# A change to a kernel

A Trainium2 kernel in raw Bass. Each change is traced through the code before it is run; then its result is given, and at the end why.

## The inputs

From the reference program:

~~~python
D_MODEL = 1024
BATCH = 1
SEQ = 256
DEPTH = 2
N_BIAS_HEADS = 8
N_BUCKETS = 32
MAX_DISTANCE = 128
Q_BLOCK = 128
NEG = -1e30
EPS = 1e-6
N_HEADS_A = 8
HEAD_DIM_A = 64
MOBA_BLOCK = 256
MOBA_TOPK = 3
LRU_WIDTH = D_MODEL // 2
LRU_BLOCKS = 8
LRU_BLOCK = LRU_WIDTH // LRU_BLOCKS
CONV_WIDTH = 4
LRU_C = 8.0
N_HEADS_C = 8
HEAD_DIM_C = D_MODEL // N_HEADS_C
N_KV_GROUPS = 2
HEADS_PER_GROUP = N_HEADS_C // N_KV_GROUPS
CMP_LEN = 32
CMP_STRIDE = 16
CMP_HIDDEN = 256
SEL_BLOCK = 64
SEL_TOPK = 16
WINDOW = 512
SEL_FORCE = 1e4
D_FF = 4 * D_MODEL
N_EVEN = (DEPTH + 1) // 2
N_ODD = DEPTH // 2
AB_IN = 3 * N_HEADS_A * HEAD_DIM_A + 2 * LRU_WIDTH
AB_OUT = N_HEADS_A * HEAD_DIM_A + LRU_WIDTH
C_KV = N_KV_GROUPS * HEAD_DIM_C
C_IN = N_HEADS_C * HEAD_DIM_C + 6 * C_KV + 3 * N_HEADS_C
C_OUT = N_HEADS_C * HEAD_DIM_C
kernel_name = 'hybrid_moba_rglru_nsa_trunk'
~~~

The reference program's inputs, by name, type and shape:

~~~text
x: float32 [1, 256, 1024]
rel_bias: float32 [32, 8]
ab_w_in: float32 [1, 1024, 2560]
ab_conv_w: float32 [1, 4, 512]
ab_conv_b: float32 [1, 512]
ab_w_rg: float32 [1, 8, 64, 64]
ab_b_rg: float32 [1, 512]
ab_w_ig: float32 [1, 8, 64, 64]
ab_b_ig: float32 [1, 512]
ab_lru_lambda: float32 [1, 512]
ab_w_out: float32 [1, 1024, 1024]
c_w_in: float32 [1, 1024, 2584]
c_cmp_pos_k: float32 [1, 32, 128]
c_cmp_pos_v: float32 [1, 32, 128]
c_cmp_k_w1: float32 [1, 4096, 256]
c_cmp_k_w2: float32 [1, 256, 128]
c_cmp_v_w1: float32 [1, 4096, 256]
c_cmp_v_w2: float32 [1, 256, 128]
c_w_out: float32 [1, 1024, 1024]
norm_mix_pre: float32 [2, 1024]
norm_mix_post: float32 [2, 1024]
norm_mlp_pre: float32 [2, 1024]
norm_mlp_post: float32 [2, 1024]
w_up: float32 [2, 1024, 4096]
w_down: float32 [2, 4096, 1024]
~~~

## The kernel

This version passes the check below. Parts that the changes do not touch are left out, as marked.

~~~python
import math
from contextlib import ExitStack
import numpy as np
import concourse.bass as bass
from concourse import mybir
F32 = mybir.dt.float32
F32R = mybir.dt.float32r
ALU = mybir.AluOpType
ACT = mybir.ActivationFunctionType
AX = mybir.AxisListType
P = 128
T = 256
TT = T // P
D = 1024
KT = D // P
FF = 4096
HEADS = 8
EPS = 1e-6
MASKED = 1e30
CHUNK = 2048
RING = 4
LEAD = 2
W = 512
CT = W // P
TAPS = 4
LRU_C = 8.0
DH_A = 64
DH_C = 128
GROUPS = 2
PER_GROUP = HEADS // GROUPS
CMP_LEN = 32
CMP_STRIDE = 16
NC = (T - CMP_LEN) // CMP_STRIDE + 1
CMP_HIDDEN = 256
NPAD = 32
BUCKETS = 32
XR, Q0, K0, V0, GR, OUT0 = 0, 2, 4, 6, 8, 10
MLP0 = 14
MLP_CHUNKS = 32
Q1 = MLP0 + MLP_CHUNKS
KS, VS, KW, VW, KC, VC = range(Q1 + 4, Q1 + 10)
CMPK, CMPV, OUT1 = Q1 + 10, Q1 + 14, Q1 + 18
MLP1 = OUT1 + 4
CHUNKS = MLP1 + MLP_CHUNKS
# ... lines 45 to 48 left out
JOBS = 3 * HEADS
def unit_of(chunk, half):
    return (2 * chunk if chunk < MLP0 else UNIT_Q1 + 2 * (chunk - Q1)) + half
LAST_OF_BRANCH = {1: MLP0 - 1, 2: Q1 - 1, 3: MLP1 - 1, 4: CHUNKS - 1}
def sq_of(u):
    return u - UNIT_MLP0 if u < UNIT_Q1 else MLP_CHUNKS + u - UNIT_MLP1
def cmp_keys(i):
    return ((i + 1) * P - CMP_LEN) // CMP_STRIDE + 1
# ... lines 57 to 67 left out
KCMP_STEP = 1 + next(s for s, units in FILL1.items() if (CMPK + 3, 1) in units)
def trunk(nc, x_in, w_stream, gains, lru_vec, lru_gate, rel_bias, bias_select, ident_in, gate_w,
          cmp_pos, cmp_w2, out):
    with ExitStack() as ctx:
        def sb(name, shape, dt=F32):
            return ctx.enter_context(nc.sbuf_tensor(name, shape, dt))
        def sem(name):
            return ctx.enter_context(nc.semaphore(name))
# ... lines 76 to 79 left out
        tok = sb("tok", [P, TT, D])
        t_hi = sb("t_hi", [P, KT, T], F32R)
        t_lo = sb("t_lo", [P, KT, T], F32R)
        gain = sb("gain", [P, 2, D])
# ... lines 84 to 91 left out
        def xc_tile(t):
            return xc[:, t // 2, (t % 2) * T:(t % 2 + 1) * T]
        def pairs(buf):
            return buf[:, :, :].rearrange("p (a b) t -> p a (b t)", a=2)
# ... lines 96 to 98 left out
        relu, square = rg[:, 0:2, :], rg[:, 2:4, :]
# ... lines 100 to 105 left out
        h_hi, h_lo = (f[:, :, :].rearrange("p w n -> p (w n)")[:, 0:4 * T].rearrange("p (s t) -> p s t", s=4)
                      for f in (flat_hi, flat_lo))
        sneg = sb("sneg", [P, 2, 3 * P])
        prob = sb("prob", [P, 2, 3 * P])
        pT = sb("pT", [P, 2, 3 * P])
        cpT = sneg[:, :, 0:T].rearrange("p i (g t) -> p i g t", g=GROUPS)
        cs = prob[:, :, 0:HEADS * 16].rearrange("p i (h n) -> p i h n", h=HEADS)
# ... lines 113 to 115 left out
        stat = sb("stat", [P, 32])
        lvec = sb("lvec", [P, CT, 8])
        sp = sb("sp", [P, 6, CT])
        ident = sb("ident", [P, P])
        table = sb("table", [BUCKETS + 1, HEADS])
        select = decay[0:BUCKETS + 1, 0:2, :].rearrange("p a t -> p (a t)")[:, 0:3 * P - 1]
        ext = mixb[0:HEADS, 0:2, :].rearrange("p a t -> p (a t)")[:, 0:3 * P - 1]
# ... lines 123 to 133 left out
        acc = ctx.enter_context(nc.psum_tensor("acc", [P, 4, 512], F32))
        wk = [ctx.enter_context(nc.psum_tensor(f"wk{i}", [P, 512], F32)) for i in range(4)]
        ext_dram = nc.dram_tensor("bias_rows", [HEADS, P, 3 * P - 1], F32, kind="Internal").ap()
        landed = [sem(f"landed{i}") for i in range(RING)]
        hi_ready, lo_ready = sem("hi_ready"), sem("lo_ready")
        half_done = sem("half_done")
        x_landed = [sem("x_landed0"), sem("x_landed1")]
# ... lines 141 to 145 left out
        ext_done, ext_read = sem("ext_done"), sem("ext_read")
        unit_done, unit_read = sem("unit_done"), sem("unit_read")
        post_sq, post_std, x_ready = sem("post_sq"), sem("post_std"), sem("x_ready")
        pre_sq, pre_std, xn_ready = sem("pre_sq"), sem("pre_std"), sem("xn_ready")
        xT_done, tT_hi, tT_ready = sem("xT_done"), sem("tT_hi"), sem("tT_ready")
        relu_ready, squared, h_ready = sem("relu_ready"), sem("squared"), sem("h_ready")
# ... lines 152 to 162 left out
        oc_ready = sem("oc_ready")
        oT_done, oT_hi, oT_ready = sem("oT_done"), sem("oT_hi"), sem("oT_ready")
        dve_step = sem("dve_step")
        def job(k):
            if k < JOBS0:
                return k, DH_A, (k % 2) * DH_A, k // 2, k // 2, k * DH_A
            branch, head = divmod(k - JOBS0, HEADS)
            g = head // PER_GROUP
            return head, DH_C, 0, head, GROUPS * branch + g, (GROUPS * branch + g) * DH_C
        block = ctx.enter_context(nc.Block())
        @block.sync
        def _(eng):
            for i in range(TT):
                eng.dma_start(x[:, i, :], x_in[i * P:(i + 1) * P, :]).then_inc(x_landed[i], 16)
            eng.dma_start(ident[:, :], ident_in).then_inc(small_landed, 16)
            for c in range(RING):
                eng.dma_start(raw[:, c, :], w_stream[c]).then_inc(landed[c], 16)
            with eng.Fori(0, CHUNKS // RING - 1) as j:
                for c in range(RING):
                    eng.wait_ge(lo_ready, j * RING + (c + 1))
                    eng.dma_start(raw[:, c, :], w_stream[bass.ds(j * RING + (RING + c), 1)]
                                  .rearrange("o p f -> (o p) f")).then_inc(landed[c], 16)
            for i in range(TT):
                eng.wait_ge(x_ready, 3 * TT + i + 1)
                eng.dma_start(out[i * P:(i + 1) * P, :], x[:, i, :]).then_inc(out_stored, 16)
            eng.wait_ge(out_stored, 16 * TT)
        @block.gpsimd
        def _(eng):
            def load_gain(which, row):
                eng.dma_start(gain[:, which, :], bass.AP(gains.tensor, row * D, [[0, P], [1, D]]))\
                   .then_inc(gain_landed[which], 16)
            load_gain(1, 0)
            eng.memset(table[:, :], 1.0).then_inc(table_one, 1)
            eng.wait_ge(table_one, 1)
            eng.dma_start(table[0:BUCKETS, :], rel_bias).then_inc(table_landed, 16)
            eng.dma_start(select, bias_select).then_inc(table_landed, 16)
            eng.dma_start(lvec[:, :, :], lru_vec).then_inc(lru_landed, 16)
            eng.dma_start(lgate, lru_gate).then_inc(lru_landed, 16)
            eng.memset(xr[:, :, 0:TAPS - 1], 0.0).then_inc(cleared, 1)
            eng.wait_ge(ext_read, 1)
            eng.dma_start(ext_dram, bass.AP(ext.tensor, ext.offset, [list(ext.ap[0]), [0, P], list(ext.ap[1])]))\
               .then_inc(ext_stored, 16)
            eng.wait_ge(ext_stored, 16)
            rows = 3 * P - 1
            for at, m0, n in ((0, P, P), (P, 0, 2 * P)):
                eng.dma_start(toep[:, :, at:at + n],
                              bass.AP(ext_dram.tensor, m0 + P - 1, [[rows - 1, P], [P * rows, HEADS], [1, n]]))\
                   .then_inc(toep_landed, 16)
            load_gain(0, 1)
            eng.wait_ge(ob_ready, 1)
            eng.dma_start(gw, gate_w).then_inc(nsa_landed, 16)
            eng.dma_start(pos, cmp_pos).then_inc(nsa_landed, 16)
            eng.dma_start(w2, cmp_w2).then_inc(nsa_landed, 16)
            for b in range(1, 4):
                eng.wait_ge(xn_ready, TT * b)
                load_gain(1, 2 * b)
                eng.wait_ge(x_ready, TT * b)
                load_gain(0, 2 * b + 1)
        @block.scalar
        def _(eng):
            def hi(c, load, used):
                eng.wait_ge(landed[c], load)
                if used is not None:
                    eng.wait_ge(half_done, used)
                nc.scalar.activation(w_hi[:, c, :], raw[:, c, :], ACT.Copy).then_inc(hi_ready, 1)
            def split(n):
                if n < CHUNKS:
                    hi(n % RING, 16 * (n // RING + 1), 2 * (n - RING + 1) if n >= RING else None)
            def norms(b, post, pre):
                if post:
                    for i in range(TT):
                        k = TT * (b - 1) + i
                        eng.wait_ge(half_done, 2 * LAST_OF_BRANCH[b] + i + 1)
                        nc.scalar.activation(tok[:, i, :], acc[:, 2 * i:2 * i + 2, :], ACT.Square,
                                             accum_out=stat[:, k:k + 1]).then_inc(post_sq, 1)
                        eng.wait_ge(post_sq, k + 1)
                        nc.scalar.activation(stat[:, 8 + k:9 + k], stat[:, k:k + 1], ACT.Sqrt,
                                             scale=1.0 / D, bias=EPS).then_inc(post_std, 1)
                if pre:
                    for i in range(TT):
                        k = TT * b + i
                        if b == 0:
                            eng.wait_ge(x_landed[i], 16)
                        else:
                            eng.wait_ge(x_ready, TT * (b - 1) + i + 1)
                        nc.scalar.activation(tok[:, i, :], x[:, i, :], ACT.Square,
                                             accum_out=stat[:, 16 + k:17 + k]).then_inc(pre_sq, 1)
                        eng.wait_ge(pre_sq, k + 1)
                        nc.scalar.activation(stat[:, 24 + k:25 + k], stat[:, 16 + k:17 + k], ACT.Sqrt,
                                             scale=1.0 / D, bias=EPS).then_inc(pre_std, 1)
                    for i in range(TT):
                        k = TT * b + i
                        for half in range(2):
                            eng.wait_ge(xT_done, 2 * k + half + 1)
                            nc.scalar.activation(
                                t_hi[:, 4 * half:4 * half + 4, i * P:(i + 1) * P],
                                wk[2 * (1 - i) + half][:, :].rearrange("p (k t) -> p k t", k=4),
                                ACT.Copy).then_inc(tT_hi, 1)
            def evacuate(c, half):
                u = unit_of(c, half)
                src = wk[half][:, 0:T]
                func, scale = ACT.Copy, 1.0
                if c < Q0:
                    dst = xr[:, 2 * c + half, TAPS - 1:]
                    if u == 0:
                        eng.wait_ge(cleared, 1)
                elif c < K0:
                    dst, scale = qT[:, 2 * (c - Q0) + half, :], -DH_A ** -0.5
                elif c < V0:
                    dst = kT[:, 2 * (c - K0) + half, :]
                elif c < GR:
                    dst = v[:, half, T * (c - V0):T * (c - V0 + 1)]
                elif c < OUT0:
                    dst, func = mixb[:, 2 * (c - GR) + half, :], ACT.Gelu_apprx_tanh
                elif c < KS:
                    dst, scale = qT[:, 2 * (c - Q1) + half, :], -DH_C ** -0.5
                elif c in (KS, KW):
                    dst = kT[:, c - KS + half, :]
                elif c in (VS, VW):
                    dst = v[:, half, T * ((c - VS) // 2):T * ((c - VS) // 2 + 1)]
                else:
                    dst = cmp_in[:, 2 * (c - KC) + half, :]
                if c == GR and half == 0:
                    eng.wait_ge(lru_b, 1)
                eng.wait_ge(half_done, 2 * c + half + 1)
                nc.scalar.activation(dst, src, func, scale=scale).then_inc(unit_read, 1)
# ... lines 289 to 297 left out
            def mlp(first, unit0):
                def relus(c, u, j4=0):
                    for s in range(2):
                        eng.wait_ge(half_done, j4 * 2 + (2 * c + s + 1))
                        if sq_of(u) >= 2:
                            eng.wait_ge(squared, j4 + (sq_of(u) + s - 1))
                        nc.scalar.activation(relu[:, s, :], wk[s][:, 0:T], ACT.Relu).then_inc(unit_read, 1)
                split(first + LEAD)
                relus(first, unit0)
                with eng.Fori(0, 7) as j:
                    for c in range(4):
                        n = first + 1 + c + LEAD
                        hi(n % RING, j * 16 + 16 * (n // RING + 1), j * 8 + 2 * (n - RING + 1))
                        if c % 2 == 0:
                            relus(first + 1 + c, unit0 + 2 + c, j * 4)
                split(first + 29 + LEAD)
                relus(first + 29, unit0 + 30)
                split(first + 30 + LEAD)
                split(first + 31 + LEAD)
            def o_parts(groups):
                for g, (i, half, bank) in enumerate(groups):
                    n = g + (0 if len(groups) == 2 else 2)
                    eng.wait_ge(oT_done, n + 1)
                    nc.scalar.activation(t_hi[:, 4 * half:4 * half + 4, i * P:(i + 1) * P],
                                         wk[bank][:, :].rearrange("p (k t) -> p k t", k=4),
                                         ACT.Copy).then_inc(oT_hi, 1)
            norms(0, False, True)
            split(0)
            split(1)
            for c in range(XR, V0 + 1):
                split(c + LEAD)
                if c == Q0:
                    eng.wait_ge(sp_ready, 1)
# ... lines 331 to 366 left out
            o_parts(((0, 0, 2), (1, 0, 3)))
            for c in range(OUT0 + 2, MLP0):
                split(c + LEAD)
            norms(1, True, True)
            mlp(MLP0, UNIT_MLP0)
            norms(2, True, True)
            for c in range(Q1, KW):
                split(c + LEAD)
                for half in range(2):
# ... lines 376 to 380 left out
            for k in range(JOBS0, JOBS):
# ... lines 382 to 385 left out
                for c, half in FILL1.get(k, []):
                    if c < CMPK:
                        evacuate(c, half)
                    elif half == 1 and c in (CMPK + 3, CMPV + 3):
                        which = (c - CMPK) // 4
                        eng.wait_ge(half_done, 2 * c + 2)
                        nc.scalar.activation(hidden[0:GROUPS * NC, which, :], wk[which][0:GROUPS * NC, 0:CMP_HIDDEN],
                                             ACT.Gelu_apprx_tanh).then_inc(cmp_gelu, 1)
            for i in range(TT):
                n = cmp_keys(i)
                eng.wait_ge(cs_ready, i + 1)
                nc.scalar.activation(ce[:, i, :, 0:n], cs[:, i, :, 0:n], ACT.Exp, scale=-1.0).then_inc(ce_exp, 1)
            o_parts([(i, half, 2 * i + half) for i in range(TT) for half in range(2)])
            for c in range(OUT1, MLP1):
                split(c + LEAD)
            norms(3, True, True)
            mlp(MLP1, UNIT_MLP1)
            norms(4, True, False)
        @block.vector
        def _(eng):
            steps = [0]
            def link(ins):
                steps[0] += 1
                ins.then_inc(dve_step, 1)
                eng.wait_ge(dve_step, steps[0])
            def lo(c, n):
                eng.wait_ge(hi_ready, n + 1)
                nc.vector.tensor_tensor(w_lo[:, c, :], raw[:, c, :], w_hi[:, c, :].bitcast(F32),
                                        ALU.subtract).then_inc(lo_ready, 1)
            def split(n):
                if n < CHUNKS:
                    lo(n % RING, n)
            def scaled(i, k0, src, which):
                link(nc.vector.reciprocal(stat[:, k0:k0 + 1], stat[:, k0:k0 + 1]))
                return nc.vector.scalar_tensor_tensor(out=tok[:, i, :], in0=src, scalar=stat[:, k0:k0 + 1],
                                                      in1=gain[:, which, :], op0=ALU.mult, op1=ALU.mult)
            def norms(b, post, pre):
                if post:
                    eng.wait_ge(gain_landed[0], 16 * b)
                    for i in range(TT):
                        k = TT * (b - 1) + i
                        eng.wait_ge(post_std, k + 1)
                        link(scaled(i, 8 + k, acc[:, 2 * i:2 * i + 2, :].rearrange("p a n -> p (a n)"), 0))
                        nc.vector.tensor_tensor(x[:, i, :], x[:, i, :], tok[:, i, :], ALU.add)\
                          .then_inc(x_ready, 1)
                if pre:
                    eng.wait_ge(gain_landed[1], 16 * (b + 1))
                    for i in range(TT):
                        k = TT * b + i
                        eng.wait_ge(pre_std, k + 1)
                        scaled(i, 24 + k, x[:, i, :], 1).then_inc(xn_ready, 1)
                    for i in range(TT):
                        k = TT * b + i
                        for half in range(2):
                            eng.wait_ge(tT_hi, 2 * k + half + 1)
                            dst = slice(4 * half, 4 * half + 4), slice(i * P, (i + 1) * P)
                            nc.vector.tensor_tensor(
                                t_lo[:, dst[0], dst[1]],
                                wk[2 * (1 - i) + half][:, :].rearrange("p (k t) -> p k t", k=4),
                                t_hi[:, dst[0], dst[1]].bitcast(F32), ALU.subtract).then_inc(tT_ready, 1)
            def scores(k):
                head = job(k)[0]
                eng.wait_ge(scores_done, k + 1)
                if k >= 2:
                    eng.wait_ge(exp_done, k - 1)
                for i, (a, n) in enumerate(((0, P), (P, 2 * P))):
                    s = nc.vector.tensor_tensor_reduce(
                        out=sneg[:, k % 2, a:a + n], in0=wk[2 + k % 2][:, a:a + n],
                        in1=toep[:, head, a:a + n], scale=1.0, scalar=3.0e38, op0=ALU.add, op1=ALU.min,
                        accum_out=mneg[:, 2 * k + i:2 * k + i + 1])
                s.then_inc(sneg_ready, 1)
            def probs_out(k):
                eng.wait_ge(pT_done, k + 1)
                if k >= 2:
                    eng.wait_ge(pv_done, k - 1)
                nc.vector.tensor_copy(pT[:, k % 2, :], acc[:, k % 2, 0:3 * P]).then_inc(pT_ready, 1)
# ... lines 462 to 505 left out
            def mlp(first, unit0):
                split(first + LEAD)
                for s in range(2):
                    squares(s, s, unit0 + s + 1, sq_of(unit0 + s))
                with eng.Fori(0, 7) as j:
                    for c in range(4):
                        n = first + 1 + c + LEAD
                        lo(n % RING, j * 4 + n)
                        if c % 2 == 0:
                            for s in range(2):
                                u = unit0 + 2 + c + s
                                squares((2 + c + s) % 4, s, j * 4 + (u + 1), j * 4 + sq_of(u))
                split(first + 29 + LEAD)
                for s in range(2):
                    u = unit0 + 30 + s
                    squares(2 + s, s, u + 1, sq_of(u))
                split(first + 30 + LEAD)
                split(first + 31 + LEAD)
            def o_parts(groups):
                for g, (i, half, bank) in enumerate(groups):
                    n = g + (0 if len(groups) == 2 else 2)
                    eng.wait_ge(oT_hi, n + 1)
                    dst = slice(4 * half, 4 * half + 4), slice(i * P, (i + 1) * P)
                    nc.vector.tensor_tensor(t_lo[:, dst[0], dst[1]],
                                            wk[bank][:, :].rearrange("p (k t) -> p k t", k=4),
                                            t_hi[:, dst[0], dst[1]].bitcast(F32), ALU.subtract)\
                      .then_inc(oT_ready, 1)
            norms(0, False, True)
            split(0)
            split(1)
            for c in range(XR, V0 + 1):
                split(c + LEAD)
                if c == XR:
                    eng.wait_ge(ext_done, 1)
                    nc.vector.tensor_copy(ext, acc[0:HEADS, 0, 0:3 * P - 1]).then_inc(ext_read, 1)
                if c == XR + 1:
                    lam = lvec[:, :, 7]
                    eng.wait_ge(lru_landed, 32)
# ... lines 544 to 598 left out
            o_parts(((0, 0, 2), (1, 0, 3)))
            for c in range(OUT0 + 2, MLP0):
                split(c + LEAD)
            norms(1, True, True)
            mlp(MLP0, UNIT_MLP0)
            norms(2, True, True)
            eng.wait_ge(nsa_landed, 48)
            link(nc.vector.tensor_copy(gw_hi[:, :, :], gw))
            nc.vector.tensor_tensor(gw_lo[:, :, :], gw, gw_hi[:, :, :].bitcast(F32), ALU.subtract)\
# ... lines 608 to 697 left out
            o_parts([(i, half, 2 * i + half) for i in range(TT) for half in range(2)])
            for c in range(OUT1, MLP1):
                split(c + LEAD)
            norms(3, True, True)
            mlp(MLP1, UNIT_MLP1)
            norms(4, True, False)
        @block.tensor
        def _(eng):
            PASSES = ((0, 0), (1, 0), (0, 1))
            t_part, w_part, h_part = (t_hi, t_lo), (w_hi, w_lo), (h_hi, h_lo)
            def group(psum, lhsT, rhs, n):
                for k in range(n):
                    for a, w in PASSES:
                        m = nc.tensor.matmul(psum, lhsT(k, a, w), rhs(k, a, w), start=k == 0 and (a, w) == (0, 0),
                                             stop=k == n - 1 and (a, w) == PASSES[-1])
                return m
            def weights(c, part):
                return w_part[part][:, c, :].rearrange("p (k n) -> p k n", k=KT)
            def up_unit(slot, half, bank):
                return group(wk[bank][:, 0:T],
                             lambda k, a, w: weights(slot, w)[:, k, half * P:(half + 1) * P],
                             lambda k, a, w: t_part[a][:, k, :], KT)
            def token_unit(slot, i, bank):
                return group(wk[bank][:, 0:T],
                             lambda k, a, w: t_part[a][:, k, i * P:(i + 1) * P],
                             lambda k, a, w: weights(slot, w)[:, k, :], KT)
            def unit(c, half):
                u = unit_of(c, half)
                if half == 0:
                    eng.wait_ge(lo_ready, c + 1)
                if u >= 2:
                    eng.wait_ge(unit_read, u - 1)
                f = token_unit if c in (V0, V0 + 1, VS, VW) else up_unit
                f(c % RING, half, half).then_inc(half_done, 1)
            def chunk(c):
                for half in range(2):
                    unit(c, half)
            def down(slot, r0, part, first, last, before_tile_1=lambda: None):
                for i in range(TT):
                    if i == 1:
                        before_tile_1()
                    for half in range(2):
                        for r in range(2):
                            for a, w in PASSES:
                                m = nc.tensor.matmul(
                                    acc[:, 2 * i + half, :],
                                    part[a][:, r0 + r, i * P:(i + 1) * P],
                                    w_part[w][:, slot, r * D + half * 512:r * D + half * 512 + 512],
                                    start=first and r == 0 and (a, w) == (0, 0),
                                    stop=last and r == 1 and (a, w) == PASSES[-1])
                    m.then_inc(half_done, 1)
            def out_chunk(c, r0, first, last, before_tile_1=lambda: None):
                eng.wait_ge(lo_ready, c + 1)
                down(c % RING, r0, t_part, first, last, before_tile_1)
            def transposed_x(b):
                for i in range(TT):
                    eng.wait_ge(xn_ready, TT * b + i + 1)
                    for half in range(2):
                        for q in range(4):
                            k = 4 * half + q
                            m = nc.tensor.transpose(wk[2 * (1 - i) + half][:, q * P:(q + 1) * P],
                                                    tok[:, i, k * P:(k + 1) * P], ident[:, :])
                        m.then_inc(xT_done, 1)
                eng.wait_ge(tT_ready, 2 * TT * (b + 1))
            def transposed_o(groups, ready, base):
                for i, half, bank in groups:
                    ready(i)
                    for q in range(4):
                        k = 4 * half + q
                        m = nc.tensor.transpose(wk[bank][:, q * P:(q + 1) * P], tok[:, i, k * P:(k + 1) * P],
                                                ident[:, :])
                    m.then_inc(oT_done, 1)
            def scores(k):
                head, d, p0, qs, ks, v0 = job(k)
                if k == 0:
                    eng.wait_ge(unit_read, unit_of(K0 + 1, 1) + 1)
                if k >= 2:
                    eng.wait_ge(sneg_ready, k - 1)
                bank = wk[2 + k % 2]
                q, kk = qT[p0:p0 + d, qs, :], kT[p0:p0 + d, ks, :]
                nc.tensor.matmul(bank[:, 0:P], q[:, 0:P], kk[:, 0:P], start=True, stop=True)
                nc.tensor.matmul(bank[:, P:3 * P], q[:, P:T], kk, start=True, stop=True).then_inc(scores_done, 1)
# ... lines 780 to 787 left out
            def values(k):
                head, d, p0, qs, ks, v0 = job(k)
                eng.wait_ge(pT_ready, k + 1)
                if k < JOBS0:
                    eng.wait_ge(unit_read, unit_of(V0 + k // 4, 1) + 1)
                if k >= 2:
                    eng.wait_ge(o_ready, k - 1)
                bank = acc[:, 2 + k % 2, :]
                pt = pT[:, k % 2, :]
                nc.tensor.matmul(bank[:, 0:d], pt[:, 0:P], v[:, 0, v0:v0 + d], start=True, stop=True)
                nc.tensor.matmul(bank[:, T:T + d], pt[:, P:2 * P], v[:, 0, v0:v0 + d], start=True, stop=False)
                nc.tensor.matmul(bank[:, T:T + d], pt[:, 2 * P:3 * P], v[:, 1, v0:v0 + d], start=False, stop=True)\
                  .then_inc(pv_done, 1)
# ... lines 801 to 849 left out
            def mlp(first, unit0):
                def up(c, u, slot):
                    eng.wait_ge(lo_ready, c + 1)
                    for s in range(2):
                        eng.wait_ge(unit_read, u + (s - 1))
                        up_unit(slot, s, s).then_inc(half_done, 1)
                def dn(c, slot, h0, ready, first_sum, last_sum):
                    eng.wait_ge(lo_ready, c + 1)
                    eng.wait_ge(h_ready, ready)
                    down(slot, h0, h_part, first_sum, last_sum)
                def body(j4, first_sum):
                    for c in range(0, 4, 2):
                        n = first + 1 + c
                        up(j4 + n, j4 + (unit0 + 2 + c), n % RING)
                        dn(j4 + (n + 1), (n + 1) % RING, c, j4 + (sq_of(unit0) + c + 2),
                           first_sum and c == 0, False)
                up(first, unit0, first % RING)
                body(0, True)
                with eng.Fori(1, 7) as j:
                    body(j * 4, False)
                n = first + 29
                up(n, unit0 + 30, n % RING)
                dn(n + 1, (n + 1) % RING, 0, sq_of(unit0) + 30, False, False)
                dn(n + 2, (n + 2) % RING, 2, sq_of(unit0) + 32, False, True)
            eng.wait_ge(small_landed, 16)
            transposed_x(0)
            chunk(XR)
            eng.wait_ge(table_landed, 32)
            nc.tensor.matmul(acc[0:HEADS, 0, 0:3 * P - 1], table[:, :], select, start=True, stop=True)\
              .then_inc(ext_done, 1)
            for c in range(XR + 1, K0 + 1):
                chunk(c)
            eng.wait_ge(xc_ready, CT)
            eng.wait_ge(lru_landed, 32)
            eng.wait_ge(ext_read, 1)
            for t in range(CT):
                for w in range(2):
# ... lines 887 to 894 left out
            eng.wait_ge(pT_ready, JOBS0)
            out_chunk(OUT0, CT, True, False, lambda: eng.wait_ge(o_ready, JOBS0))
            transposed_o(((0, 0, 2), (1, 0, 3)), lambda i: None, 0)
            out_chunk(OUT0 + 1, CT + 2, False, False)
            eng.wait_ge(oT_ready, 2)
            out_chunk(OUT0 + 2, 0, False, False)
            out_chunk(OUT0 + 3, 2, False, True)
            transposed_x(1)
            mlp(MLP0, UNIT_MLP0)
            transposed_x(2)
            for c in range(Q1, KW):
                chunk(c)
            eng.wait_ge(gw_ready, 1)
            for i in range(TT):
                group(wk[2 + i][:, 0:3 * HEADS], lambda k, a, w: t_part[a][:, k, i * P:(i + 1) * P],
                      lambda k, a, w: (gw_hi, gw_lo)[w][:, k, :], KT).then_inc(gates_done, 1)
            eng.wait_ge(unit_read, unit_of(VS, 1) + 1)
            eng.wait_ge(gates_ready, TT)
            def extra(s):
                if s == KCMP_STEP:
                    hidden_turned(0)
                if s == KCMP_STEP + 1:
                    compressed(0)
            def filler(c, half):
                cmp_unit(c, half)
# ... lines 920 to 950 left out
            transposed_o([(i, half, 2 * i + half) for i in range(TT) for half in range(2)],
                         lambda i: eng.wait_ge(oc_ready, i + 1), 2)
            eng.wait_ge(oT_ready, 6)
            for c in range(4):
                out_chunk(OUT1 + c, 2 * c, c == 0, c == 3)
            transposed_x(3)
            mlp(MLP1, UNIT_MLP1)
def bucket_rows():
    exact = BUCKETS // 2
    rows = np.zeros((BUCKETS + 1, 3 * P - 1), np.float32)
    for j in range(3 * P - 1):
        n = T - 1 - j
        if n < 0:
            rows[BUCKETS, j] = MASKED
        elif n < exact:
            rows[n, j] = -1.0
        else:
            large = exact + int(math.log(n / exact) / math.log(128 / exact) * (BUCKETS - exact))
            rows[min(large, BUCKETS - 1), j] = -1.0
    return rows
def columns(w):
    k, n = w.shape
    return w.reshape(k // P, P, n // 256, 256).transpose(2, 1, 0, 3).reshape(n // 256, P, -1)
def rows(w):
    return w.reshape(-1, 2, P, D).transpose(0, 2, 1, 3).reshape(-1, P, 2 * D)
def places(w):
    return w.reshape(-1, 8, P, CMP_HIDDEN).transpose(0, 2, 1, 3).reshape(-1, P, CHUNK)
def kernel(**inputs):
# ... lines 979 to 983 left out
    part = lambda lo, n: columns(w_in[:, lo:lo + n])
    def mlp_stream(layer):
        up, down = columns(a["w_up"][layer]), rows(a["w_down"][layer])
        order = [up[0]]
        for c in range(15):
            order += [up[c + 1], down[c]]
        return np.stack(order + [down[15]])
    def c_part(j):
        lo = HEADS * DH_C + j * GROUPS * DH_C
        return columns(c_in[:, lo:lo + GROUPS * DH_C])
# ... lines 994 to 1018 left out
    for name, value in fed.items():
        value = np.ascontiguousarray(value)
        arrays[name] = value
        args.append(nc.dram_tensor(name, value.shape, mybir.dt.from_np(value.dtype), kind="ExternalInput").ap())
    out = nc.dram_tensor("out", [T, D], F32, kind="ExternalOutput").ap()
# ... lines 1024 to 1027 left out
~~~

## The check

Each version is built for the chip and then run in the instruction-level simulator with its race detector on. The run must end, and the outputs must be finite and agree with the reference within bounds. A version can fail by a data race, a semaphore race, a deadlock, NaN or inf, wrong values, a read of memory that it has not written, or a refusal by the build. The simulator fills memory that was never written with NaN and refuses most reads of bytes that still belong to an earlier tile.

## Change 1, to the kernel above

~~~diff
--- before.py
+++ after.py
@@ -49,6 +49,7 @@
 JOBS = 3 * HEADS
 def unit_of(chunk, half):
     return (2 * chunk if chunk < MLP0 else UNIT_Q1 + 2 * (chunk - Q1)) + half
+OPENS = {0: XR, 1: MLP0, 2: Q1, 3: MLP1}
 LAST_OF_BRANCH = {1: MLP0 - 1, 2: Q1 - 1, 3: MLP1 - 1, 4: CHUNKS - 1}
 def sq_of(u):
     return u - UNIT_MLP0 if u < UNIT_Q1 else MLP_CHUNKS + u - UNIT_MLP1
@@ -106,6 +107,7 @@
         h_hi, h_lo = (f[:, :, :].rearrange("p w n -> p (w n)")[:, 0:4 * T].rearrange("p (s t) -> p s t", s=4)
                       for f in (flat_hi, flat_lo))
         sneg = sb("sneg", [P, 2, 3 * P])
+        junk = sneg[:, :, :].rearrange("p a n -> p (a n)").bitcast(mybir.dt.bfloat16)[:, 0:D]
         prob = sb("prob", [P, 2, 3 * P])
         pT = sb("pT", [P, 2, 3 * P])
         cpT = sneg[:, :, 0:T].rearrange("p i (g t) -> p i g t", g=GROUPS)
@@ -163,6 +165,8 @@
         oc_ready = sem("oc_ready")
         oT_done, oT_hi, oT_ready = sem("oT_done"), sem("oT_hi"), sem("oT_ready")
         dve_step = sem("dve_step")
+        def unit_bank(c, half):
+            return acc[:, half, :] if c - 1 in OPENS.values() else wk[half]
         def job(k):
             if k < JOBS0:
                 return k, DH_A, (k % 2) * DH_A, k // 2, k // 2, k * DH_A
@@ -214,7 +218,7 @@
             eng.dma_start(pos, cmp_pos).then_inc(nsa_landed, 16)
             eng.dma_start(w2, cmp_w2).then_inc(nsa_landed, 16)
             for b in range(1, 4):
-                eng.wait_ge(xn_ready, TT * b)
+                eng.wait_ge(xn_ready, 2 * TT * b)
                 load_gain(1, 2 * b)
                 eng.wait_ge(x_ready, TT * b)
                 load_gain(0, 2 * b + 1)
@@ -228,39 +232,42 @@
             def split(n):
                 if n < CHUNKS:
                     hi(n % RING, 16 * (n // RING + 1), 2 * (n - RING + 1) if n >= RING else None)
-            def norms(b, post, pre):
-                if post:
-                    for i in range(TT):
-                        k = TT * (b - 1) + i
-                        eng.wait_ge(half_done, 2 * LAST_OF_BRANCH[b] + i + 1)
-                        nc.scalar.activation(tok[:, i, :], acc[:, 2 * i:2 * i + 2, :], ACT.Square,
-                                             accum_out=stat[:, k:k + 1]).then_inc(post_sq, 1)
-                        eng.wait_ge(post_sq, k + 1)
-                        nc.scalar.activation(stat[:, 8 + k:9 + k], stat[:, k:k + 1], ACT.Sqrt,
-                                             scale=1.0 / D, bias=EPS).then_inc(post_std, 1)
-                if pre:
-                    for i in range(TT):
-                        k = TT * b + i
-                        if b == 0:
-                            eng.wait_ge(x_landed[i], 16)
-                        else:
-                            eng.wait_ge(x_ready, TT * (b - 1) + i + 1)
-                        nc.scalar.activation(tok[:, i, :], x[:, i, :], ACT.Square,
-                                             accum_out=stat[:, 16 + k:17 + k]).then_inc(pre_sq, 1)
-                        eng.wait_ge(pre_sq, k + 1)
-                        nc.scalar.activation(stat[:, 24 + k:25 + k], stat[:, 16 + k:17 + k], ACT.Sqrt,
-                                             scale=1.0 / D, bias=EPS).then_inc(pre_std, 1)
-                    for i in range(TT):
-                        k = TT * b + i
-                        for half in range(2):
-                            eng.wait_ge(xT_done, 2 * k + half + 1)
-                            nc.scalar.activation(
-                                t_hi[:, 4 * half:4 * half + 4, i * P:(i + 1) * P],
-                                wk[2 * (1 - i) + half][:, :].rearrange("p (k t) -> p k t", k=4),
-                                ACT.Copy).then_inc(tT_hi, 1)
+            def post(b, i):
+                k = TT * (b - 1) + i
+                last = LAST_OF_BRANCH[b]
+                eng.wait_ge(half_done, 2 * last - 1 if i == 0 else 2 * last + 2)
+                nc.scalar.activation(junk, acc[:, 2 * i:2 * i + 2, :], ACT.Square,
+                                     accum_out=stat[:, k:k + 1]).then_inc(post_sq, 1)
+                eng.wait_ge(post_sq, k + 1)
+                nc.scalar.activation(stat[:, 8 + k:9 + k], stat[:, k:k + 1], ACT.Sqrt,
+                                     scale=1.0 / D, bias=EPS).then_inc(post_std, 1)
+            def pre(b, i):
+                k = TT * b + i
+                if b == 0:
+                    eng.wait_ge(x_landed[i], 16)
+                else:
+                    eng.wait_ge(x_ready, TT * (b - 1) + i + 1)
+                nc.scalar.activation(junk, x[:, i, :], ACT.Square,
+                                     accum_out=stat[:, 16 + k:17 + k]).then_inc(pre_sq, 1)
+                eng.wait_ge(pre_sq, k + 1)
+                nc.scalar.activation(stat[:, 24 + k:25 + k], stat[:, 16 + k:17 + k], ACT.Sqrt,
+                                     scale=1.0 / D, bias=EPS).then_inc(pre_std, 1)
+            def turned(b, i):
+                for half in range(2):
+                    eng.wait_ge(xT_done, 2 * (TT * b + i) + half + 1)
+                    nc.scalar.activation(t_hi[:, 4 * half:4 * half + 4, i * P:(i + 1) * P],
+                                         wk[2 + half][:, :].rearrange("p (k t) -> p k t", k=4),
+                                         ACT.Copy).then_inc(tT_hi, 1)
+            def boundary(b):
+                post(b, 0)
+                pre(b, 0)
+                post(b, 1)
+                turned(b, 0)
+                pre(b, 1)
+                turned(b, 1)
             def evacuate(c, half):
                 u = unit_of(c, half)
-                src = wk[half][:, 0:T]
+                src = unit_bank(c, half)[:, 0:T]
                 func, scale = ACT.Copy, 1.0
                 if c < Q0:
                     dst = xr[:, 2 * c + half, TAPS - 1:]
@@ -301,15 +308,19 @@
                         eng.wait_ge(half_done, j4 * 2 + (2 * c + s + 1))
                         if sq_of(u) >= 2:
                             eng.wait_ge(squared, j4 + (sq_of(u) + s - 1))
-                        nc.scalar.activation(relu[:, s, :], wk[s][:, 0:T], ACT.Relu).then_inc(unit_read, 1)
-                split(first + LEAD)
-                relus(first, unit0)
-                with eng.Fori(0, 7) as j:
+                        bank = unit_bank(c, s) if isinstance(j4, int) else wk[s]
+                        nc.scalar.activation(relu[:, s, :], bank[:, 0:T], ACT.Relu).then_inc(unit_read, 1)
+                def body(j):
                     for c in range(4):
                         n = first + 1 + c + LEAD
                         hi(n % RING, j * 16 + 16 * (n // RING + 1), j * 8 + 2 * (n - RING + 1))
                         if c % 2 == 0:
                             relus(first + 1 + c, unit0 + 2 + c, j * 4)
+                split(first + LEAD)
+                relus(first, unit0)
+                body(0)
+                with eng.Fori(1, 7) as j:
+                    body(j)
                 split(first + 29 + LEAD)
                 relus(first + 29, unit0 + 30)
                 split(first + 30 + LEAD)
@@ -321,7 +332,10 @@
                     nc.scalar.activation(t_hi[:, 4 * half:4 * half + 4, i * P:(i + 1) * P],
                                          wk[bank][:, :].rearrange("p (k t) -> p k t", k=4),
                                          ACT.Copy).then_inc(oT_hi, 1)
-            norms(0, False, True)
+            for i in range(TT):
+                pre(0, i)
+            for i in range(TT):
+                turned(0, i)
             split(0)
             split(1)
             for c in range(XR, V0 + 1):
@@ -367,9 +381,9 @@
             o_parts(((0, 0, 2), (1, 0, 3)))
             for c in range(OUT0 + 2, MLP0):
                 split(c + LEAD)
-            norms(1, True, True)
+            boundary(1)
             mlp(MLP0, UNIT_MLP0)
-            norms(2, True, True)
+            boundary(2)
             for c in range(Q1, KW):
                 split(c + LEAD)
                 for half in range(2):
@@ -398,9 +412,10 @@
             o_parts([(i, half, 2 * i + half) for i in range(TT) for half in range(2)])
             for c in range(OUT1, MLP1):
                 split(c + LEAD)
-            norms(3, True, True)
+            boundary(3)
             mlp(MLP1, UNIT_MLP1)
-            norms(4, True, False)
+            for i in range(TT):
+                post(4, i)
         @block.vector
         def _(eng):
             steps = [0]
@@ -415,34 +430,47 @@
             def split(n):
                 if n < CHUNKS:
                     lo(n % RING, n)
-            def scaled(i, k0, src, which):
-                link(nc.vector.reciprocal(stat[:, k0:k0 + 1], stat[:, k0:k0 + 1]))
-                return nc.vector.scalar_tensor_tensor(out=tok[:, i, :], in0=src, scalar=stat[:, k0:k0 + 1],
-                                                      in1=gain[:, which, :], op0=ALU.mult, op1=ALU.mult)
-            def norms(b, post, pre):
-                if post:
+            def post(b, i):
+                k = TT * (b - 1) + i
+                std = stat[:, 8 + k:9 + k]
+                if i == 0:
                     eng.wait_ge(gain_landed[0], 16 * b)
-                    for i in range(TT):
-                        k = TT * (b - 1) + i
-                        eng.wait_ge(post_std, k + 1)
-                        link(scaled(i, 8 + k, acc[:, 2 * i:2 * i + 2, :].rearrange("p a n -> p (a n)"), 0))
-                        nc.vector.tensor_tensor(x[:, i, :], x[:, i, :], tok[:, i, :], ALU.add)\
-                          .then_inc(x_ready, 1)
-                if pre:
+                eng.wait_ge(post_std, k + 1)
+                link(nc.vector.reciprocal(std, std))
+                link(nc.vector.scalar_tensor_tensor(out=tok[:, i, :],
+                                                    in0=acc[:, 2 * i:2 * i + 2, :].rearrange("p a n -> p (a n)"),
+                                                    scalar=std, in1=gain[:, 0, :], op0=ALU.mult, op1=ALU.mult))
+                nc.vector.tensor_tensor(x[:, i, :], x[:, i, :], tok[:, i, :], ALU.add).then_inc(x_ready, 1)
+            def pre(b, i):
+                k = TT * b + i
+                std = stat[:, 24 + k:25 + k]
+                if b == 0:
+                    eng.wait_ge(x_landed[i], 16)
+                else:
+                    eng.wait_ge(x_ready, TT * (b - 1) + i + 1)
+                if i == 0:
                     eng.wait_ge(gain_landed[1], 16 * (b + 1))
-                    for i in range(TT):
-                        k = TT * b + i
-                        eng.wait_ge(pre_std, k + 1)
-                        scaled(i, 24 + k, x[:, i, :], 1).then_inc(xn_ready, 1)
-                    for i in range(TT):
-                        k = TT * b + i
-                        for half in range(2):
-                            eng.wait_ge(tT_hi, 2 * k + half + 1)
-                            dst = slice(4 * half, 4 * half + 4), slice(i * P, (i + 1) * P)
-                            nc.vector.tensor_tensor(
-                                t_lo[:, dst[0], dst[1]],
-                                wk[2 * (1 - i) + half][:, :].rearrange("p (k t) -> p k t", k=4),
-                                t_hi[:, dst[0], dst[1]].bitcast(F32), ALU.subtract).then_inc(tT_ready, 1)
+                link(nc.vector.tensor_tensor(tok[:, i, :], x[:, i, :], gain[:, 1, :], ALU.mult))
+                eng.wait_ge(pre_std, k + 1)
+                link(nc.vector.reciprocal(std, std))
+                for half in range(2):
+                    cols = tok[:, i, half * 512:(half + 1) * 512]
+                    nc.vector.tensor_scalar(cols, cols, std, None, ALU.mult).then_inc(xn_ready, 1)
+            def turned(b, i):
+                for half in range(2):
+                    eng.wait_ge(tT_hi, 2 * (TT * b + i) + half + 1)
+                    dst = slice(4 * half, 4 * half + 4), slice(i * P, (i + 1) * P)
+                    nc.vector.tensor_tensor(t_lo[:, dst[0], dst[1]],
+                                            wk[2 + half][:, :].rearrange("p (k t) -> p k t", k=4),
+                                            t_hi[:, dst[0], dst[1]].bitcast(F32), ALU.subtract)\
+                      .then_inc(tT_ready, 1)
+            def boundary(b):
+                post(b, 0)
+                pre(b, 0)
+                post(b, 1)
+                turned(b, 0)
+                pre(b, 1)
+                turned(b, 1)
             def scores(k):
                 head = job(k)[0]
                 eng.wait_ge(scores_done, k + 1)
@@ -530,14 +558,17 @@
                                             wk[bank][:, :].rearrange("p (k t) -> p k t", k=4),
                                             t_hi[:, dst[0], dst[1]].bitcast(F32), ALU.subtract)\
                       .then_inc(oT_ready, 1)
-            norms(0, False, True)
+            for i in range(TT):
+                pre(0, i)
+            for i in range(TT):
+                turned(0, i)
             split(0)
             split(1)
             for c in range(XR, V0 + 1):
                 split(c + LEAD)
                 if c == XR:
                     eng.wait_ge(ext_done, 1)
-                    nc.vector.tensor_copy(ext, acc[0:HEADS, 0, 0:3 * P - 1]).then_inc(ext_read, 1)
+                    nc.vector.tensor_copy(ext, acc[0:HEADS, 3, 0:3 * P - 1]).then_inc(ext_read, 1)
                 if c == XR + 1:
                     lam = lvec[:, :, 7]
                     eng.wait_ge(lru_landed, 32)
@@ -599,9 +630,9 @@
             o_parts(((0, 0, 2), (1, 0, 3)))
             for c in range(OUT0 + 2, MLP0):
                 split(c + LEAD)
-            norms(1, True, True)
+            boundary(1)
             mlp(MLP0, UNIT_MLP0)
-            norms(2, True, True)
+            boundary(2)
             eng.wait_ge(nsa_landed, 48)
             link(nc.vector.tensor_copy(gw_hi[:, :, :], gw))
             nc.vector.tensor_tensor(gw_lo[:, :, :], gw, gw_hi[:, :, :].bitcast(F32), ALU.subtract)\
@@ -698,9 +729,10 @@
             o_parts([(i, half, 2 * i + half) for i in range(TT) for half in range(2)])
             for c in range(OUT1, MLP1):
                 split(c + LEAD)
-            norms(3, True, True)
+            boundary(3)
             mlp(MLP1, UNIT_MLP1)
-            norms(4, True, False)
+            for i in range(TT):
+                post(4, i)
         @block.tensor
         def _(eng):
             PASSES = ((0, 0), (1, 0), (0, 1))
@@ -746,19 +778,46 @@
                                     start=first and r == 0 and (a, w) == (0, 0),
                                     stop=last and r == 1 and (a, w) == PASSES[-1])
                     m.then_inc(half_done, 1)
+            def closing(c, slots, r0, part, ready):
+                for n in range(2):
+                    eng.wait_ge(lo_ready, c + n + 1)
+                ready()
+                for i in range(TT):
+                    for n in range(2):
+                        for half in range(2):
+                            for r in range(2):
+                                for a, w in PASSES:
+                                    m = nc.tensor.matmul(
+                                        acc[:, 2 * i + half, :],
+                                        part[a][:, r0[n] + r, i * P:(i + 1) * P],
+                                        w_part[w][:, slots[n], r * D + half * 512:r * D + half * 512 + 512],
+                                        start=False, stop=n == 1 and r == 1 and (a, w) == PASSES[-1])
+                        if (i, n) != (0, 0):
+                            m.then_inc(half_done, 1 if (i, n) != (1, 1) else 2)
             def out_chunk(c, r0, first, last, before_tile_1=lambda: None):
                 eng.wait_ge(lo_ready, c + 1)
                 down(c % RING, r0, t_part, first, last, before_tile_1)
-            def transposed_x(b):
+            def turned(b, i):
+                for half in range(2):
+                    eng.wait_ge(xn_ready, 2 * (TT * b + i) + half + 1)
+                    for q in range(4):
+                        k = 4 * half + q
+                        m = nc.tensor.transpose(wk[2 + half][:, q * P:(q + 1) * P],
+                                                tok[:, i, k * P:(k + 1) * P], ident[:, :])
+                    m.then_inc(xT_done, 1)
+                eng.wait_ge(tT_ready, 2 * (TT * b + i + 1))
+            def opening(b):
+                c0 = OPENS[b]
                 for i in range(TT):
-                    eng.wait_ge(xn_ready, TT * b + i + 1)
-                    for half in range(2):
-                        for q in range(4):
-                            k = 4 * half + q
-                            m = nc.tensor.transpose(wk[2 * (1 - i) + half][:, q * P:(q + 1) * P],
-                                                    tok[:, i, k * P:(k + 1) * P], ident[:, :])
-                        m.then_inc(xT_done, 1)
-                eng.wait_ge(tT_ready, 2 * TT * (b + 1))
+                    turned(b, i)
+                    for c in (c0, c0 + 1):
+                        eng.wait_ge(lo_ready, c + 1)
+                        for half in range(2):
+                            m = group(unit_bank(c, half)[:, i * P:(i + 1) * P],
+                                      lambda k, a, w: weights(c % RING, w)[:, k, half * P:(half + 1) * P],
+                                      lambda k, a, w: t_part[a][:, k, i * P:(i + 1) * P], KT)
+                            if i == 1:
+                                m.then_inc(half_done, 1)
             def transposed_o(groups, ready, base):
                 for i, half, bank in groups:
                     ready(i)
@@ -860,24 +919,25 @@
                 def body(j4, first_sum):
                     for c in range(0, 4, 2):
                         n = first + 1 + c
-                        up(j4 + n, j4 + (unit0 + 2 + c), n % RING)
+                        if first_sum and c == 0:
+                            eng.wait_ge(unit_read, unit0 + 4)
+                        else:
+                            up(j4 + n, j4 + (unit0 + 2 + c), n % RING)
                         dn(j4 + (n + 1), (n + 1) % RING, c, j4 + (sq_of(unit0) + c + 2),
                            first_sum and c == 0, False)
-                up(first, unit0, first % RING)
                 body(0, True)
                 with eng.Fori(1, 7) as j:
                     body(j * 4, False)
                 n = first + 29
                 up(n, unit0 + 30, n % RING)
-                dn(n + 1, (n + 1) % RING, 0, sq_of(unit0) + 30, False, False)
-                dn(n + 2, (n + 2) % RING, 2, sq_of(unit0) + 32, False, True)
+                closing(n + 1, [(n + 1) % RING, (n + 2) % RING], (0, 2), h_part,
+                        lambda: eng.wait_ge(h_ready, sq_of(unit0) + 32))
             eng.wait_ge(small_landed, 16)
-            transposed_x(0)
-            chunk(XR)
+            opening(0)
             eng.wait_ge(table_landed, 32)
-            nc.tensor.matmul(acc[0:HEADS, 0, 0:3 * P - 1], table[:, :], select, start=True, stop=True)\
+            nc.tensor.matmul(acc[0:HEADS, 3, 0:3 * P - 1], table[:, :], select, start=True, stop=True)\
               .then_inc(ext_done, 1)
-            for c in range(XR + 1, K0 + 1):
+            for c in range(XR + 2, K0 + 1):
                 chunk(c)
             eng.wait_ge(xc_ready, CT)
             eng.wait_ge(lru_landed, 32)
@@ -897,12 +957,11 @@
             transposed_o(((0, 0, 2), (1, 0, 3)), lambda i: None, 0)
             out_chunk(OUT0 + 1, CT + 2, False, False)
             eng.wait_ge(oT_ready, 2)
-            out_chunk(OUT0 + 2, 0, False, False)
-            out_chunk(OUT0 + 3, 2, False, True)
-            transposed_x(1)
+            closing(OUT0 + 2, [(OUT0 + 2) % RING, (OUT0 + 3) % RING], (0, 2), t_part, lambda: None)
+            opening(1)
             mlp(MLP0, UNIT_MLP0)
-            transposed_x(2)
-            for c in range(Q1, KW):
+            opening(2)
+            for c in range(Q1 + 2, KW):
                 chunk(c)
             eng.wait_ge(gw_ready, 1)
             for i in range(TT):
@@ -951,9 +1010,10 @@
             transposed_o([(i, half, 2 * i + half) for i in range(TT) for half in range(2)],
                          lambda i: eng.wait_ge(oc_ready, i + 1), 2)
             eng.wait_ge(oT_ready, 6)
-            for c in range(4):
-                out_chunk(OUT1 + c, 2 * c, c == 0, c == 3)
-            transposed_x(3)
+            for c in range(2):
+                out_chunk(OUT1 + c, 2 * c, c == 0, False)
+            closing(OUT1 + 2, [(OUT1 + 2) % RING, (OUT1 + 3) % RING], (4, 6), t_part, lambda: None)
+            opening(3)
             mlp(MLP1, UNIT_MLP1)
 def bucket_rows():
     exact = BUCKETS // 2
~~~

### Trace

1. The diff, in order.
- `OPENS = {0: XR, 1: MLP0, 2: Q1, 3: MLP1}`, and `junk`, a bf16 view over `sneg`.
- `unit_bank`: chunks 1, MLP0+1, Q1+1 and MLP1+1 go to `acc` banks 0 and 1, the rest to `wk[half]`.
- GpSimd: the gain reload threshold on `xn_ready` becomes `2 * TT * b`.
- ScalarE: `norms` is split into `post`, `pre`, `turned` and `boundary`; squares go to `junk`; `turned` reads `wk[2 + half]`; `evacuate` and `relus` use `unit_bank`; trip 0 of the MLP loop is peeled.
- ScalarE start: `pre(0, i)` twice, `turned(0, i)` twice, then `split(0)`, `split(1)`.
- VectorE: the same split; `xn_ready` now rises twice per tile; the same start order; `ext` is read from `acc` bank 3.
- TensorE: `closing` merges the last two down chunks, `turned` and `opening` replace `transposed_x`, `mlp` drops its first two ups, and the bias matmul writes bank 3.

2. `junk` size and dtype. `sneg` holds 2*384 = 768 fp32 words, so 1536 bf16 elements, of which 1024 are used. The ScalarE output is in SBUF, and `accum_out` stays in fp32 `stat`. Successive writes are separated by `eng.wait_ge(post_sq, k + 1)` and `eng.wait_ge(pre_sq, k + 1)`. Before a boundary, TensorE's `half_done` stands behind any matmul or transpose that read `cpT`. After it, VectorE's `wait_ge(pre_std, k + 1)` precedes its next score write. No fault here.

3. `closing` counts. Take last = 13 (branch 1, chunks 12 and 13). On entry `half_done` is 24. Tile 0 ends at 25, (1, 0) gives 26, and (1, 1) adds 2 for 28. ScalarE's `post(1, 0)` waits for `2 * last - 1` = 25, and `post(1, 1)` waits for 28. Tile 0 is in banks 0 and 1 and tile 1 in banks 2 and 3, so the overlapping read is in other banks. The increment of 2 sits on an engine instruction. The Trainium skill's opening page lists compute semaphores as incrementing by 1; no builder check on that is printed, so a small doubt stays open.

4. Ring slots at `closing`. It needs `lo_ready` 14. `split(13)` is issued at c = 11 and needs `half_done` 2*(13-4+1) = 20, which chunk 9 supplies. `split(15)` needs 24, supplied by `out_chunk(OUT0 + 1, ...)`. For the MLP, `split(first + 33)` needs all chunks through first+29, and `closing` holds only first+30 and first+31. Both progress.

5. PSUM reuse in `opening(b)` for b of 1 or more. Writing `acc` banks 0 and 1 for chunk c0+1 needs VectorE's and ScalarE's reads of tile 0 finished. `turned(b, 0)` waits on `xn_ready`, which follows the linked `scalar_tensor_tensor` of `post(b, 0)`, itself behind `post_std`. That is ordered. The tile 1 group reuses each bank with `start=True`; this clears bits and not data, and the tile 0 columns are never accumulated into again. `eng.wait_ge(unit_read, unit0 + 4)` covers all four relus before `dn` rewrites banks 0 and 1.

6. `wk[2 + half]` serves both tiles. TensorE leaves `turned(b, 0)` only after `wait_ge(tT_ready, 2 * (TT * b + i + 1))`, which follows both ScalarE's and VectorE's reads. Tile 1's transposes are therefore safe.

7. Do the waits of `boundary(b)` form a cycle for b = 1? VectorE runs post 0, pre 0, post 1, turned 0, pre 1, turned 1, and ScalarE the same. TensorE runs turned 0, the tile 0 groups of MLP0 and MLP0+1, then turned 1. The groups need `lo_ready` 15 and 16. VectorE issued `split(14)` and `split(15)` in `for c in range(OUT0 + 2, MLP0)`, ahead of `boundary(1)`. There is no cycle. The same holds at b = 2 and b = 3, where `split(first + 30 + LEAD)` and `split(first + 31 + LEAD)`, or the OUT1 splits, come first.

8. Does b = 0 have the same lead? VectorE's start is
`for i in range(TT): pre(0, i)`, `for i in range(TT): turned(0, i)`, `split(0)`, `split(1)`.
Run by hand:
- VectorE's `pre(0, 0)` and `pre(0, 1)` finish with `xn_ready` = 4. They need only `x_landed`, `gain_landed[1]` and `pre_std`, all of which arrive.
- TensorE, `opening(0)`, i = 0: `turned(0, 0)` waits for `xn_ready` 1 and 2 and makes `xT_done` = 2.
- ScalarE's `turned(0, 0)` raises `tT_hi` to 2, and VectorE's raises `tT_ready` to 2. TensorE passes `wait_ge(tT_ready, 2)`.
- TensorE then takes c = 0: `eng.wait_ge(lo_ready, c + 1)`, that is `lo_ready` >= 1.
- VectorE is in `turned(0, 1)`, half 0: `wait_ge(tT_hi, 3)`.
- ScalarE is in `turned(0, 1)`, half 0: `wait_ge(xT_done, 3)`.
- `xT_done` 3 comes only from TensorE's `turned(0, 1)`, which is at i = 1, behind the `lo_ready` wait.

9. Could `lo_ready` reach 1 some other way? Its only printed increment is in VectorE's `lo`, and the first call is `split(0)`, behind `turned(0, 1)`. `lo` also needs `hi_ready` 1, and ScalarE's `split(0)` likewise stands behind its own `turned(0, 1)`. The diff's context shows the lines directly between these loops and the splits, with nothing left out there. The sync engine only waits on `lo_ready`. The old order was safe because `transposed_x(0)` turned both tiles before `chunk(XR)` first waited on `lo_ready`. The cycle is closed: TensorE waits on VectorE, VectorE on ScalarE, ScalarE on TensorE.

10. Remaining places. The gain threshold `2 * TT * b` = 4b matches two increments per tile over b boundaries. The bias matmul and the `ext` copy both name bank 3. `evacuate` for chunk 1 reads `acc` banks 0 and 1, matching `opening`. Left-out helpers such as `squares` and `recurrence` are reached only after the stall.

11. Weighing. The stall at the first opening needs no particular timing and comes before any weight matmul. No race or uninitialised read was found ahead of it. Only a build objection to the increment of 2 could precede it, and nothing printed supports one. The forecast is a deadlock in `opening(0)`, with `lo_ready` at 0, `tT_hi` at 2 and `xT_done` at 2.

Verdict before the run: it deadlocks (chance of passing: 2 in 100).

### Result

The version deadlocked.

~~~text
DeadlockException: Deadlock detected!
simulate(): machine quiescent with 57 timeline(s) still parked — deadlock:
  core 0 I-122: parked on SemWait { wait: SyncWait { sync_type: semaphore, id: 121, ant_name: Some("ext_read"), wait_mode: sem_ge_imm, wait_value: Some(1), wait_reg: None }, receive_overhead_ns: 8 }
  core 0 I-158: parked on SemWait { wait: SyncWait { sync_type: semaphore, id: 130, ant_name: Some("xT_done"), wait_mode: sem_ge_imm, wait_value: Some(3), wait_reg: None }, receive_overhead_ns: 8 }
  core 0 I-1862: parked on SemWait { wait: SyncWait { sync_type: semaphore, id: 105, ant_name: Some("lo_ready"), wait_mode: sem_ge_imm, wait_value: Some(1), wait_reg: None }, receive_overhead_ns: 29 }
[cut]
~~~

## Trying a fix

Steps 8 and 9 found this cycle. `xT_done` at 3 is ScalarE's `turned(0, 1)`; `lo_ready` at 1 fits TensorE's first group; `ext_read` at 1 is GpSimd, downstream. The message is cut. Both engines must issue `split(0)` and `split(1)` before `turned`; later boundaries already do.

~~~diff
--- before.py
+++ after.py
@@ -335,8 +335,8 @@
             for i in range(TT):
                 pre(0, i)
-            for i in range(TT):
-                turned(0, i)
             split(0)
             split(1)
+            for i in range(TT):
+                turned(0, i)
             for c in range(XR, V0 + 1):
                 split(c + LEAD)
@@ -561,8 +561,8 @@
             for i in range(TT):
                 pre(0, i)
-            for i in range(TT):
-                turned(0, i)
             split(0)
             split(1)
+            for i in range(TT):
+                turned(0, i)
             for c in range(XR, V0 + 1):
                 split(c + LEAD)
~~~

The two splits need only `landed` and `hi_ready`, so `lo_ready` reaches 2 without `xT_done`. TensorE then finishes both tile 0 groups and turns tile 1. No count or buffer changes. The remaining risk is a second fault that the early stall hid: the increment of 2 in `closing`, the shared `acc` banks, or a left-out helper that still expects the old banks. The printed waits on those banks hold, so a pass is likely. Chance of passing: 83 in 100.

The patched version passed the check.

The run confirms that both hunks together cure the deadlock and that no hidden second fault fails the check; neither hunk was run alone, and no chip ran it. "must issue `split(0)` and `split(1)` before `turned`" is too strong: preceding `turned(0, 1)` suffices. So the patch adds more order than the cure needs: `turned(0, 0)` now also waits for the first two weight loads and their splits. "both tile 0 groups" miscounts: two chunks of two halves make four.

## Why change 1 failed

The rule comes from the code: each engine runs its waits in program order, so an increment placed behind a wait cannot satisfy anything that this wait depends on.

In the passing kernel, `transposed_x(0)` turned both tiles before `chunk(XR)` waited on `lo_ready`, so the splits could stand last. Moving them on one engine alone leaves the other engine's link closed. A chip would hang too.

The trace in hindsight. The forecast was right. Step 8 decided it, and step 9 closed the cycle by finding the only printed increment of `lo_ready` behind `turned(0, 1)`. The printed part of the message shows TensorE's and ScalarE's links; VectorE's wait for `tT_hi` at 3 is read from the code.

The recount gives 25, 26 and 28 in `closing`, and `lo_ready` 15 and 16 for the MLP0 opening, as steps 3 and 7 have them. Step 4 places `split(13)` at c = 11, inside left-out lines.

The doubt in steps 3 and 11 over the increment of 2 is settled for the build and the simulator: the patched version keeps that line and passes.

To carry over. When a change puts a wait on one engine ahead of work that other engines await, list that wait. Check that no engine on the chain to the awaited increment has to wait for that work first, at the first pass as well as at the later ones.
